# A change to a kernel

A Trainium2 kernel in raw Bass. Each change is traced through the code before it is run; then its result is given, and at the end why.

## The inputs

From the reference program:

~~~python
D_MODEL = 1024
BATCH = 1
SEQ = 512
DEPTH = 1
CHUNK = 64
MIX_WIDTH = D_MODEL
LRU_WIDTH = MIX_WIDTH // 2
ATT_WIDTH = MIX_WIDTH - LRU_WIDTH
LRU_BLOCKS = 8
LRU_BLOCK_W = LRU_WIDTH // LRU_BLOCKS
CONV_W = 4
LRU_C = 8.0
ATT_HEADS = 8
ATT_HEAD_DIM = ATT_WIDTH // ATT_HEADS
Q_BLOCK = 128
D_FF = -(-8 * D_MODEL // (3 * 256)) * 256
IN_COLS = 2 * LRU_WIDTH + 3 * ATT_WIDTH
EPS = 1e-6
GRID_W = 64
HEAD_DIM = 64
NA_HEADS = 8
NA_KH_MAX = 8
NA_KW = 16
NA_QBLK = 16
NA_BAND = 2 * NA_KW
NA_W = NA_HEADS * HEAD_DIM
GQA_HEADS = 8
GQA_KV_HEADS = 2
GQA_QBLK = 128
ROPE_THETA = 10000.0
GQA_Q_W = GQA_HEADS * HEAD_DIM
GQA_KV_W = GQA_KV_HEADS * HEAD_DIM
MEM_TOKENS = 256
MEM_HEADS = 4
MEM_HEAD_DIM = 128
MEM_W = MEM_HEADS * MEM_HEAD_DIM
N_BRANCH = 3
BRANCH_WIDTH = 512
GATE_W = N_BRANCH * D_MODEL
IN_W = 3 * NA_W + GQA_Q_W + 2 * GQA_KV_W + MEM_W + GATE_W
N_EXPERTS = 16
EC_CAPACITY_FACTOR = 2
D_FF_EXPERT = 1024
LN_EPS = 1e-5
RMS_EPS = 1e-6
NEG_INF = -1e30
def setup_inputs(seed=0):
    out = dict(first_inputs(seed))
    for name, value in second_inputs(seed + 1).items():
        if name != "x":
            out[name + "_2"] = value
    return out
def setup_inputs(seed=0):
    import zlib
    import numpy as np
    out = dict(_drawn_inputs(seed))
    spreads = {}
    factors = {'b_rg': 8.0,
     'b_ig': 8.0,
     'b_gate_2': 8.0,
     'na_rpb_2': 28.167,
     'gqa_q_gain_2': 8.0,
     'gqa_k_gain_2': 8.0,
     'ln2_b_2': 2.751}
    for name, (base, spread) in spreads.items():
        noise = np.random.default_rng([zlib.crc32(name.encode()), seed]).standard_normal(out[name].shape)
        drawn = base * np.exp(spread * noise) if base else spread * noise
        out[name] = __import__('jax').numpy.asarray(drawn.astype(out[name].dtype))
    for name, factor in factors.items():
        out[name] = (out[name] * factor).astype(out[name].dtype)
    return out
~~~

## The kernel

This version passes the check below. Parts that the changes do not touch are left out, as marked.

~~~python
from contextlib import ExitStack
import numpy as np
import concourse.bass as bass
from concourse import mybir
P = 128
S = 512
D = 1024
KT = D // P
TT = S // P
UC = 256
DFF = 2816
E = 16
CAP = 64
DFE = 1024
M = 256
QE = 4
RS = 13
EARLY = 2
HALVED = 4
AFTER_LOGITS = 30
IN_X = (22, 26)
ALPHA = 2.0 ** 0.25
NEG = -1e30
# ... lines 24 to 26 left out
ALU = mybir.AluOpType
ACT = mybir.ActivationFunctionType
AX = mybir.AxisListType.X
C_ID, C_LT, C_NEG, C_NAM, C_ONE, C_TC = 0, 128, 256, 384, 480, 608
C_EPS6, C_EPS5, C_COS, C_SIN, C_IOTA = 612, 613, 614, 742, 870
C_N1 = C_IOTA
C_N = C_IOTA + S
V_GMIX, V_GFFN, V_CW, V_CB, V_BRG, V_BIG, V_LAM, V_GLRU, V_GATT, V_BG, V_GQ = 0, 8, 16, 32, 36, 40, 44, 48, 52, 56, 80
V_N = 80 + 128
class Step:
    def __init__(self, kind, counts, after=None, kw=None, dst=None, src=None,
                 u=None, w=None, c0=0, K=KT, mode=None, evac=None, nt=S, row0=0, who=(), r0=0,
                 dh=None, dl=None, nf=0, T=TT, k0=0, cols=UC, scale=None, perm=False, f32=False, const=1.0, n0=0,
                 d=0, grow=None, rows=None,
                 att=None, h=0, half=0, n=0, hs=(), qt=(), nkt=(), a=None):
        self.kind, self.counts, self.after, self.kw, self.dst, self.src = kind, counts, after, kw, dst, src
# ... lines 43 to 51 left out
def number(plan):
    at = {}
    for st in plan:
        st.at = dict(at)
        for s, n in st.counts.items():
            at[s] = at.get(s, 0) + n
        st.end = dict(at)
    return at
def build(nc, x, w_in, w_out, w_ffn_in, w_ffn_out, mem, w_in2, w_memkv, w_branch, w_out2, w_router,
# ... lines 61 to 63 left out
    def at(name, kb, shape, dt=F32):
        return nc.alloc_sbuf_tensor_at(name, shape, dt, offset=base + int(kb * 1024), align_bytes=32)
    def sem(name):
        return ctx.enter_context(nc.semaphore(name))
    XH = at("XH", 0, [P, KT, S], F32R)
    XL = at("XL", 16, [P, KT, S], F32R)
    YSQ = at("YSQ", 24, [P, 4, S])
    X2T = at("X2T", 0, [P, KT, S])
    WH = at("WH", 32, [P, 2, KT * UC], F32R)
    WL = at("WL", 48, [P, 2, KT * UC], F32R)
    AH = at("AH", 64, [P, KT, S], F32R)
    AL = at("AL", 80, [P, KT, S], F32R)
    XN = at("XN", 64, [P, TT, D])
    MH = at("MH", 144.5, [P, KT, M], F32R)
    ML = at("ML", 152.5, [P, KT, M], F32R)
    LX = at("LX", 64, [P, 4, 3 + S])
    LTH = at("LTH", 64, [P, 4, S])
    LG = at("LG", 72.25, [P, 4, S])
    LC = at("LC", 80.5, [P, 4, S])
    LI = at("LI", 88.5, [P, 4, S])
    YL_ = at("YL_", 80.5, [P, 4, S])
    SE = at("SE", 64, [P, 2, 2, S])
    SK = at("SK", 72, [P, 2, 2, S])
    SC = at("SC", 201.5, [P, 2, S + 1])
    MSK = at("MSK", 205.5625, [P, S])
    SQ = at("SQ", 80, [P, P])
    YAL = at("YAL", 88.5, [P, 4, S], F32R)
    YH2 = at("YH2", 64, [P, 4, S], F32R)
    YL2 = at("YL2", 80, [P, 4, S], F32R)
    TMP = at("TMP", 189.5, [P, 4, S])
    VN = at("VN", 72, [P, TT, 512])
    GQT = at("GQT", 88, [P, TT, 512])
    R0 = 96.5
    LR = at("LR", R0 + 40, [P, 4, S])
    MEMT = at("MEMT", R0 + 40, [P, 2, D])
    RAW = at("RAW", R0, [P, 2, KT * UC])
    RING = [at(f"RING{i}", kb, [P, 2048]) for i, kb in enumerate((*(R0 + 8 * i for i in range(8)), 181.5, 189.5, 197.5, 56, 16))]
    ONCE = {n: [at(f"ONCE{n}{h}", kb, [P, 1024]) for h, kb in enumerate(kbs)]
            for n, kbs in ((15, (36, 28)), (34, (48, 52)), (AFTER_LOGITS, (24, 32)), (38, (40, 44)))}
    QT = at("QT", R0 + 16, [P, 4, S])
    KTT = at("KTT", R0 + 24, [P, 4, S])
    VT = at("VT", R0 + 32, [P, TT, 512])
    YAH = at("YAH", R0 + 40, [P, 4, S], F32R)
    FG = at("FG", R0 + 16, [P, 2, S])
    FP = at("FP", R0 + 20, [P, 2, S])
    VB = at("VB", R0 + 32, [P, 4, 2, 512])
    QG = at("QG", R0 + 16, [P, 4, S])
    KG = at("KG", R0 + 24, [P, 2, S])
    QM = at("QM", R0 + 32, [P, 4, S])
    RT = at("RT", R0 + 48, [P, 3, 640])
    GFIN = at("GFIN", R0 + 24, [P, D])
    LN1R = at("LN1R", 8, [P, 2, D])
    RES = at("RES", 64, [P, TT, D])
    LGP = at("LGP", 32, [P, S])
    SEL = at("SEL", 34, [P, E])
    LNC = at("LNC", 180.9375, [P, 2, KT])
    GT = [at(f"GT{i}", kb, [P, 2, 2, S]) for i, kb in enumerate((72, 88, R0 + 40))]
    MG = at("MG", R0 + 48, [P, KT, S])
    X = at("X", 160.5, [P, TT, D])
    ONCE.update({n: [X[:, 2 * i + h, :] for h in range(2)] for i, n in enumerate(IN_X)})
    B48 = at("B48", 160.5, [P, 8, 8, 48])
    CST = at("CST", 176.5, [P, C_N1])
    VEC = at("VEC", 180, [P, V_N])
    ST = at("ST", 181, [P, 128])
    MKT = at("MKT", 181.5, [P, 4, M])
    MV = at("MV", 185.5, [P, 2, 512])
    PB = at("PB", 189.5, [P, 2, 2, S])
    SN = PB[:, :, :, M:]
    PT = at("PT", 197.5, [P, 4, 256])
    KVT = at("KVT", 201.5, [P, TT, 256])
    BD = at("BD", 201.5, [P, 2, 4, P])
    YH3 = at("YH3", 160.5, [P, 4, S], F32R)
    YL3 = at("YL3", 168.5, [P, 4, S], F32R)
    RTOK = at("RTOK", 0, [P, TT, 34], F32R)
    SLOT = at("SLOT", 0.5625, [P, TT, E])
    CHO = at("CHO", 1, [P, 2, TT, E], F32R)
    CSUM = at("CSUM", 1.5, [P, 2, TT, E])
    LTR = at("LTR", 2, [P, P], F32R)
    ONR = at("ONR", 2.5, [P, P], F32R)
    GX = at("GX", 3, [P, 2, 34])
    THR = at("THR", 3.375, [32, 1])
    OHT = at("OHT", 4, [P, TT, QE * CAP], F32R)
    XS = [at(f"XS{i}", kb, [P, KT, QE, CAP]) for i, kb in enumerate((8, 48))]
    SS = at("SS", 24, [P, 2, S], F32R)
    HT = at("HT", 28, [P, 2, KT, P])
    SG = at("SG", 36, [P, DFE])
    YHM = at("YHM", 40, [P, D], F32R)
    YLM = at("YLM", 44, [P, D], F32R)
    YH7 = at("YH7", 8, [P, D], F32R)
    YL7 = at("YL7", 12, [P, D], F32R)
    JUNK = at("JUNK", 48, [P, 4, 512])
    IOTA = at("IOTA", 205.5, [P, S])
    GCOL = at("GCOL", 180.8125, [P, E // 2])
    ICOL = at("ICOL", 180.875, [P, E // 2])
    IDR = at("IDR", 180, [P, P], F32R)
    LN2R = at("LN2R", 0, [P, 2, D])
    AF = at("AF", 12, [32, 256])
    VAL = at("VAL", 14, [32, CAP])
    VSW = at("VSW", 14.25, [32, CAP])
    VMX = at("VMX", 14.5, [32, CAP])
    WR = at("WR", 34.25, [P, KT, 32])
    LGT = at("LGT", 15.5, [P, TT, E])
    X2H = at("X2H", 64, [P, TT, D], F32R)
    X2L = at("X2L", 80, [P, TT, D], F32R)
    ps = [ctx.enter_context(nc.psum_tensor(f"bank{i}", [P, 512], F32)) for i in range(8)]
    LIN, SB, TR, PV = ps[0:3], ps[3:5], ps[5:7], ps[7]
    TXB = [TR[0], TR[1], SB[0], SB[1]]
    ident = CST[:, C_ID:C_ID + P]
    ROWS = CST[0:16, C_LT:C_LT + 256]
# ... lines 173 to 175 left out
    def vec(c, n=1):
        return VEC[:, c:c + n]
    raw_in = [sem(f"raw_in{i}") for i in range(2)]
    names = """w_hi w_lo res evA evD act_hi act_lo tx_ps tx_hi tx_lo ms sd rc nrm conv gmm sig ysm w0_hi w0_lo
               lexp lgl lt lm2 lsq lin lrec ysq yn yhi ylo qk mx e_ab msk p tr ptA ptD pv o rope rxn rope_p
               ms_hi ms_lo saved band0 band1 x2h x2l lgp lgs afp af top ixp rtok cols colg rcp pn ohi t1A t1D wrp xt_ps xtA xtD lgc lg2 sq ass rat lrs asq arc fms fsd fnr ftn fnrm""".split()
    names.extend(["rms_q", "rsd_q"])
    s = {n: sem(n) for n in names}
# ... lines 184 to 186 left out
    xd = nc.dram_tensor("x_saved", (S, D), F32, kind="Internal").ap().rearrange("(t p) d -> p t d", p=P)
    win_rpb = nc.dram_tensor("win_rpb", (16, 120, 48), F32, kind="Internal").ap()
# ... lines 189 to 193 left out
    def wait(e, name, values, less=0):
        v = values.get(name, 0) - less
        if v > 0:
            e.wait_ge(s[name], v)
# ... lines 198 to 201 left out
    def add(kind, counts, **kw):
        st = Step(kind, counts, **kw)
        plan.append(st)
        return st
    def unit(w, c0, K, mode, evac, dst=None, src="x", nt=S, row0=0, k0=0, split=0, **kw):
        nres = {"F": 2, "T": nt // 256, "wide": TT}[mode]
        sh = []
        for r in range(nres):
            if evac == "ffn":
                sh.append("act" if r == 0 else "dve")
            elif evac in ("accX", "mixX", "branch"):
                sh.append("dve")
            elif evac in ("gate", "naq", "scaled"):
                sh.append("act")
            else:
# ... lines 217 to 228 left out
    def rest(st, now=None):
        now = now or range(len(st.now), len(st.who))
        sh = [st.who[r] for r in now]
        more = add("rest", dict(res=len(sh), evA=sh.count("act"), evD=sh.count("dve")), a=st)
        more.now = now
        return more
    def in_two(*args, first=1, **kw):
        made = []
        return [lambda: made.append(unit(*args, split=first, **kw)), lambda: rest(made[0])]
    def in_parts(*args, parts, **kw):
        made = []
        def part(i):
            return lambda: rest(made[0], range(i, i + 1)) if i else made.append(unit(*args, split=1, **kw))
        return [part(i) for i in range(parts)]
    def take_banks(st):
        for r in range(len(st.who)):
            b = (len(results) if not lin_of else lin_of[-1] + 1) % (2 if narrow else 3)
            prev_of.append(max((i for i, c in enumerate(lin_of) if c == b), default=None))
            lin_of.append(b)
            results.append((st, r))
    def tx(src, dh, dl, nf, T, scale=None, perm=False, f32=False, const=1.0, **kw):
        st = add("tx", dict(tx_ps=nf, tx_hi=nf, tx_lo=0 if f32 else nf), src=src, dh=dh, dl=dl, nf=nf,
                 T=T, scale=scale, perm=perm, f32=f32, const=const, n0=len(txs), kw=kw)
        txs.extend([st] * nf)
        return st
    def rms(src, dst, d, grow=None, **kw):
        return add("rms", dict(sd=TT, rc=TT, nrm=TT), src=src, dst=dst, d=d, grow=grow, kw=kw)
    atts = []
    def attention(kind, heads, halves, fill, after):
# ... lines 258 to 274 left out
        def w_step(i):
            add("W", dict(p=2), a=mine[i])
        def x_step(i):
            add("X", dict(p=2), a=mine[i])
        def n_step(i):
            mine[i].norm = add("N", dict(rcp=1, pn=1), a=mine[i])
        def fill_step(i):
            for f in fill.get(i, ()):
                f()
        def t_step(i):
            add("T", dict(tr=1), a=mine[i])
        def c_step(i):
            mine[i].c = add("C", dict(ptA=1, ptD=int(mine[i].nkt[1] > 2)), a=mine[i])
        def o_step(i):
            mine[i].o = add("O", dict(pv=1, o=1, ohi=1, sq=int(kind == "stick")), a=mine[i])
        turn = (((s_step, 0), (w_step, 0), (t_step, 1), (c_step, 1), (o_step, 2), (fill_step, 0)) if kind == "stick" else
                ((s_step, 0), (o_step, 3), (t_step, 2), (c_step, 2), (x_step, 0), (n_step, 1), (fill_step, 0)))
        for i in range(n + max(lag for _, lag in turn)):
            for f, lag in turn:
                if f is fill_step or 0 <= i - lag < n:
                    f(i - lag)
# ... lines 296 to 298 left out
    def memk(j):
        return lambda: unit(w_memkv[0], UC * j, KT, "F", "copy", dst=lambda r: MKT[:, 2 * j + r, :], src="m", nt=M)
    def memv(j):
        return lambda: unit(w_memkv[0], 512 + UC * j, KT, "T", "copy", dst=lambda r: MV[:, :, UC * j:UC * j + UC],
                            src="m", nt=M)
# ... lines 304 to 314 left out
    def lg(j):
        return unit(win, 512 + UC * j, KT, "F", "copy", dst=lambda r: LG[:, 2 * j + r, :])
# ... lines 317 to 322 left out
    def made(args, kw, now):
        return unit(*args, **kw) if now else (args, kw)
    def queries(j, now=True):
        return made((win, 1024 + UC * j, KT, "F", "scaled"), dict(dst=lambda r: QT[:, 2 * j + r, :], scale=0.125), now)
    def keys(j, now=True):
        return made((win, 1536 + UC * j, KT, "F", "copy"), dict(dst=lambda r: KTT[:, 2 * j + r, :]), now)
    def vals(j, now=True):
        return made((win, 2048 + UC * j, KT, "T", "copy"),
                    dict(dst=lambda r: VT[:, 2 * r:2 * r + 2, UC * j:UC * j + UC]), now)
# ... lines 332 to 340 left out
    def norm_sum():
        st = add("lnorm", dict(res=1, evA=1, lrs=1), after=qkv[1], who=["act"], r0=len(results))
        take_banks(st)
    def out_half(j, h, unit=unit, **kw):
        return unit(w_out[0], 512 * j, 4, "wide", "accX", src=("xl", "ya")[h], row0=512 * h, part=h, **kw)
    def halves(part):
        return in_two(*part[0], **part[1])
# ... lines 348 to 359 left out
    rms(X, XN, D, after=plan[-1])
# ... lines 361 to 373 left out
    def naq(j):
        return (win2, UC * j, KT, "F", "naq"), dict(dst=lambda r: QT[:, 2 * j + r, :])
    def nak(j):
        return (win2, 512 + UC * j, KT, "F", "copy"), dict(dst=lambda r: KTT[:, 2 * j + r, :])
    def nav(j):
        return (win2, 1024 + UC * j, KT, "T", "copy"), dict(dst=lambda r: VN[:, 2 * r:2 * r + 2, UC * j:UC * j + UC])
    def gqm(j):
        return (win2, 2304 + UC * j, KT, "F", "scaled"), dict(dst=lambda r: QM[:, 2 * j + r, :], scale=float(P) ** -0.5)
    def gate_home(g, j):
        return MG[:, 2 * j:2 * j + 2, :] if g == 0 else GT[(2 * g + j // 2 - 2) % 3][:, j % 2, :, :]
    def gate(g, j):
        return (win2, 2816 + D * g + UC * j, KT, "F", "gate"), dict(g=g, j=j)
    def branch(g, j):
        return (w_branch[0, g], UC * j, 4, "F", "branch"), dict(src=f"y{g}", g=g, j=j)
    def whole(part):
        args, kw = part
        return unit(*args, **kw)
    def pieces_of(*parts):
        return [f for args, kw in parts for f in in_two(*args, **kw)]
    bands = []
    def na_band():
        bands.append(add("band", {f"band{len(bands) // 4}": 16 * 4}, half=len(bands) // 4, h=len(bands) % 4))
# ... lines 396 to 398 left out
    def rope_tile(t):
        add("rope", dict(rope=1, rxn=1, rope_p=1), half=t, after=kvu)
# ... lines 401 to 430 left out
    def msplit(f0, n):
        add("msplit", dict(ms_hi=n, ms_lo=n), n0=f0, n=n)
# ... lines 433 to 464 left out
    SRC = {"x": (XH, XL), "xl": (XH[:, 0:4], XL[:, 0:4]), "ya": (YAH, YAL), "m": (MH, ML), "a": (AH, AL), "y0": (YH2, YL2), "y1": (YH3, YL3),
           "y2": (YH2, YL2)}
    def bank_free(e, st, n):
        if prev_of[n] is not None:
            evacuated(e, prev_of[n])
        if lin_of[n]:
            wait(e, "e_ab", st.at)
        if lin_of[n] == 2:
            wait(e, "mx", st.at)
            wait(e, "p", st.at)
    class Chain:
        def __init__(self, e, name):
            self.e, self.s, self.n = e, sem(name), 0
        def link(self, ins):
            ins.then_inc(self.s, 1)
            self.n += 1
            self.e.wait_ge(self.s, self.n)
        def sign(self, ins):
            ins.then_inc(self.s, 1)
            self.n += 1
            return self.n
        def need(self, value):
            self.e.wait_ge(self.s, value)
    def pieces(a, b):
        bank = TR[b][:, :].rearrange("p (k q) -> p k q", k=2)
        if a.nkt[0] >= 2 * b + 2:
            return [(PT[:, 2 * b:2 * b + 2, :], bank)]
        return [(PT[:, 2 * b, :], bank[:, 0, :])]
    score_banks, score_prev = [], []
    for a in atts:
        turn = [3, 4, 2]
        for j in range(2):
            b = turn[(2 * a.n + j) % len(turn)]
            score_prev.append(max((i for i, c in enumerate(score_banks) if c == b), default=None))
            score_banks.append(b)
    def score_bank(a, j):
        return ps[score_banks[2 * a.n + j]]
    def evacuated(e, n):
        a, d = res_shares[n]
        if a:
            e.wait_ge(s["evA"], a)
        if d:
            e.wait_ge(s["evD"], d)
# ... lines 508 to 520 left out
    def shaped(st, bank):
        if st.mode == "F":
            return bank[:, :st.nt]
        if st.mode == "wide":
            return bank[:, :]
        return bank[:, :].rearrange("p (t c) -> p t c", t=2)
# ... lines 527 to 539 left out
    def rope_views():
        return (RT[:, 0, :].rearrange("p (h c) -> p h c", h=10),
                RT[:, 1, :].rearrange("p (i h c) -> p i h c", i=2, h=10),
                RT[:, 2, :].rearrange("p (i h c) -> p i h c", i=2, h=10))
    def rotate(engine, link, t, two, i, factors, op):
        xn = rope_views()[0]
        for n, col in enumerate(factors):
            f = CST[:, col + 32 * t:col + 32 * t + 32].unsqueeze(1).to_broadcast([P, 10, 32])
            ins = engine.tensor_tensor(two[:, n], xn[:, :, n::2], f, ALU.mult)
        link(ins)
        q = GQT[:, t, :].rearrange("p (h c) -> p h c", h=8)
        engine.tensor_tensor(q[:, :, i::2], two[:, 0, 0:8], two[:, 1, 0:8], op)
        kk = KVT[:, t, 0:128].rearrange("p (h c) -> p h c", h=2)
        return engine.tensor_tensor(kk[:, :, i::2], two[:, 0, 8:10], two[:, 1, 8:10], op)
    def tokens_first(st, f, bank, dst):
        t, g = divmod(f, 2)
        return bank.rearrange("p (f c) -> p f c", c=P), dst[:, 4 * g:4 * g + 4, t * P:t * P + P]
    QUADS = E // QE
    ring_in = [sem(f"ring_in{i}") for i in range(RS)]
    once_in = {n: sem(f"once_in{n}") for n in ONCE}
    used_half = sem("used_half")
    row1_ps, spread1, row_ps, spread, resid, whole = (sem(n) for n in "row1_ps spread1 row_ps spread resid whole".split())
    (used, oht, ssr, gth, xsc, su, hm, tp, hc, yh, yl, sct, acc) = (
        sem(n) for n in "used oht ssr gth xsc su hm tp hc yh yl sct acc".split())
    GU = [LIN[0], LIN[1], LIN[2], PV]
    YB = [[LIN[2], PV] if g % 2 else SB for g in range(E // 2)]
    FB = [LIN[0:2], [LIN[2], PV], TR, SB]
    gu_v = w_gu[0].rearrange("e (k p) f -> p (e k) f", p=P)
    dn_v = w_down[0].rearrange("e (i p k) d -> p (e i) (k d)", k=2, p=P)
    todo = [(kind, 2 * q + i) for q in range(QUADS) for kind in "GD" for i in range(2)]
    order = [(kind, g, c) for kind, g in todo for c in range(16 if kind == "G" else 8)]
    chunks = len(order)
    done_at = {(kind, g): n + 1 for n, (kind, g, c) in enumerate(order)}
    ringed = [n for n in range(chunks) if n not in ONCE]
    place_of = {n: r for r, n in enumerate(ringed)}
    def ring_place(n):
        return place_of.get(n)
    def weight(n, f):
        r = ring_place(n)
        return ONCE[n][f // 1024][:, f % 1024:f % 1024 + 512] if r is None else RING[r % RS][:, f:f + 512]
    LAST = E // 2 - 1
    FIN = (0, 2, 3, 1)
    last_in = [sem(f"last_in{h}") for h in range(2)]
    row_half, fsc, fct = sem("row_half"), sem("fsc"), sem("fct")
    def scattered_last(t, h):
        return 7 + h if t == FIN[-1] else 3 * h + FIN.index(t) + 1
    def experts_sp(sp):
        def source(n):
            kind, g, c = order[n]
            if kind == "G":
                return gu_v[:, 8 * (2 * g + c % 2) + c // 2, :]
            return dn_v[:, (2 * g + c % 2) * 4 + c // 2, :]
        def load(n):
            src, r = source(n), ring_place(n)
            if r is not None:
                sp.dma_start(RING[r % RS][:, :], src).then_inc(ring_in[r % RS], 16)
                return
            for h in range(2):
                if n == AFTER_LOGITS and h:
                    sp.wait_ge(s["lg2"], 1)
                sp.dma_start(ONCE[n][h][:, :], src[:, 1024 * h:1024 * h + 1024]).then_inc(once_in[n], 16)
        wait(sp, "pv", total)
        for r in (2, 3, 4, 8, 9, 10):
            load(ringed[r])
        wait(sp, "ms_hi", total)
        wait(sp, "ms_lo", total)
        for r in (5, 6, 7):
            load(ringed[r])
        wait(sp, "w_lo", total)
        for r in (0, 1):
            load(ringed[r])
        wait(sp, "res", total)
        for n in (*ringed[RS - 2:RS], 15, 34, 38, AFTER_LOGITS):
            load(n)
        sp.wait_ge(s["x2l"], TT)
        sp.wait_ge(s["xt_ps"], KT)
        for n in IN_X:
            load(n)
        def slot_free(n):
            sp.wait_ge(used, ringed[ring_place(n) - RS] + 1)
        for n in range(0, HALVED, 2):
            for h in range(2):
                sp.wait_ge(*((used, n + 2) if h else (used_half, n // 2 + 1)))
                for r in (RS + n, RS + n + 1):
                    src, c = source(ringed[r]), slice(1024 * h, 1024 * h + 1024)
                    sp.dma_start(RING[r % RS][:, c], src[:, c]).then_inc(ring_in[r % RS], 16)
        for n in ringed[RS + HALVED:-2]:
            slot_free(n)
            load(n)
        for h in range(2):
            for n in (chunks - 2, chunks - 1):
                if h == 0:
                    slot_free(n)
                src = dn_v[:, (2 * LAST + n % 2) * 4 + 3, :].rearrange("p (k d) -> p k d", k=2)
                slot = RING[ring_place(n) % RS][:, :].rearrange("p (k d) -> p k d", k=2)
                c = slice(512 * h, 512 * h + 512)
                sp.dma_start(slot[:, :, c], src[:, :, c]).then_inc(last_in[h], 16)
        both, left, right = slice(0, D), slice(0, 512), slice(512, D)
        for done, n, t, c in ((s["fnr"], 1, 0, both), (s["fnr"], 2, 3, both), (s["fnr"], 3, 2, left),
                              (s["fnrm"], 1, 1, left), (s["fnrm"], 2, 1, right), (s["fnr"], 4, 2, right)):
            sp.wait_ge(done, n)
            sp.dma_start(out[0].rearrange("(t p) d -> t p d", p=P)[t][:, c], X[:, t, c]).then_inc(out_in, 16)
        sp.wait_ge(out_in, 16 * 6)
    def experts_pool(pool, link):
# ... lines 644 to 653 left out
        for t in range(TT):
            nc.gpsimd.tensor_tensor(RES[:, t, :], RES[:, t, :], LN1R[:, 1, :], ALU.add).then_inc(resid, 1)
        for i, t in enumerate(FIN):
            pool.wait_ge(s["x2h"], TT + i + 1)
            nc.gpsimd.tensor_tensor(X2L[:, t, :], X[:, t, :], X2H[:, t, :].bitcast(F32),
# ... lines 659 to 665 left out
    def experts_act(act, chain):
        A = nc.scalar.activation
# ... lines 668 to 692 left out
        def outputs(g):
            act.wait_ge(s["colg"], g // 2 + 1)
            if g and g < LAST:
                act.wait_ge(sct, 8 * g)
            dst = YH7 if g == LAST else YHM
            for h in range(2):
                if g == LAST:
                    act.wait_ge(row_half, h + 1)
                A(dst[:, 512 * h:512 * h + 512], YB[g][h][:, :], ACT.Copy, scale=GCOL[:, g:g + 1]).then_inc(yh, 1)
        def residual_rows(q):
            act.wait_ge(row1_ps, q + 1)
            A(LN1R[:, q // 2, 512 * (q % 2):512 * (q % 2) + 512], LIN[q % 2][:, :], ACT.Copy,
              scale=ALPHA).then_inc(spread1, 1)
        def rows_spread(q):
            act.wait_ge(row_ps, q + 1)
            A(LN2R[:, q // 2, 512 * (q % 2):512 * (q % 2) + 512], TR[1][:, :], ACT.Copy).then_inc(spread, 1)
        def tokens(p, batches):
            for d in (2 * j + i for j in batches for i in range(2)):
                act.wait_ge(gth, KT * p + d + 1)
                bank = SB[d % 2][:, 0:QE * CAP]
                A(XS[p % 2][:, d, :, :], bank.rearrange("p (e c) -> p e c", e=QE), ACT.Identity,
                  scale=LNC[:, 0, d:d + 1], bias=LNC[:, 1, d:d + 1]).then_inc(xsc, 1)
        def gated(g):
            act.wait_ge(used, done_at["G", g])
            if g:
                act.wait_ge(tp, 2 * g)
            for h in range(2):
                A(SG[:, 512 * h:512 * h + 512], GU[h][:, :], ACT.Silu).then_inc(su, 1)
        def hidden(g):
            for i in range(2):
                act.wait_ge(tp, 2 * g + i + 1)
                A(HT[:, g % 2, 4 * i:4 * i + 4, :], TR[i][:, :].rearrange("p (f s) -> p f s", s=P),
                  ACT.Copy).then_inc(hc, 1)
        tokens(0, range(4))
        for kind, g in todo:
            if kind == "D":
                if g == 1:
                    tokens(1, range(1))
                if g == LAST - 3:
                    for q in range(4):
                        residual_rows(q)
                if g == LAST:
                    act.preload_act_table_set("sqrt_and_others")
                else:
                    act.wait_ge(used, done_at["D", g])
                outputs(g)
                continue
            if g == 2:
                tokens(1, range(1, 4))
            if g % 2 and 1 < g < LAST:
                tokens(g // 2 + 1, range(4))
            if g == LAST:
                A(IDR[:, :], ident, ACT.Copy)
                for t in FIN:
                    act.wait_ge(whole, t + 1)
                    A(X2H[:, t, :], X[:, t, :], ACT.Copy).then_inc(s["x2h"], 1)
                for q in range(4):
                    rows_spread(q)
            gated(g)
            hidden(g)
        def root(t):
            act.wait_ge(s["fms"], (0, 3, 1).index(t) + 1)
            A(ST[:, 4 + t:5 + t], ST[:, 97 + 2 * t:98 + 2 * t], ACT.Sqrt,
              bias=CST[:, C_EPS5:C_EPS5 + 1]).then_inc(s["fsd"], 1)
        def scaled(t, turn):
            act.wait_ge(fct, turn)
            A(X[:, t, :], X[:, t, :], ACT.Copy, scale=ST[:, 8 + t:9 + t]).then_inc(s["ftn"], 1)
        mean, part, square = ST[:, 100:101], ST[:, 72:74], ST[:, 74:77]
        for h in range(2):
            act.wait_ge(fsc, scattered_last(2, h))
            ins = A(JUNK[:, h, :], FB[2][h][:, :], ACT.Identity, scale=1.0 / D, accum_out=part[:, h:h + 1])
        chain.link(ins)
        chain.link(A(mean, part[:, 0:1], ACT.Identity, bias=part[:, 1:2]))
        root(0)
        for h in range(2):
            ins = A(JUNK[:, 2 + h, :], FB[2][h][:, :], ACT.Square, scale=-1.0, bias=mean, accum_out=square[:, h:h + 1])
        chain.link(ins)
        chain.link(A(square[:, 2:3], square[:, 0:1], ACT.Identity, bias=square[:, 1:2]))
        A(ST[:, 6:7], square[:, 2:3], ACT.Sqrt, scale=1.0 / D, bias=CST[:, C_EPS5:C_EPS5 + 1]).then_inc(s["fsd"], 1)
        scaled(0, 1)
        root(3)
        scaled(3, 2)
        scaled(2, 3)
        root(1)
    def experts_dve(dve, chain):
        V, link = nc.vector, chain.link
        for k in range(1, KT, 2):
            dve.wait_ge(s["xt_ps"], k + 1)
            V.tensor_scalar(X2T[:, k, :], TX8[k][:, :], LNC[:, 0, k:k + 1], LNC[:, 1, k:k + 1], ALU.mult,
                            ALU.add).then_inc(s["xtD"], 1)
        dve.wait_ge(s["lg2"], 1)
        lg = LIN[0][:, 0:TT * E].rearrange("p (t e) -> p t e", e=E)
        link(V.tensor_reduce(ST[:, 0:4], lg, AX, ALU.max))
        V.tensor_tensor(LGT[:, :, :], lg, ST[:, 0:4].unsqueeze(2).to_broadcast([P, TT, E]),
                        ALU.subtract).then_inc(s["lgs"], 1)
        dve.wait_ge(s["afp"], 1)
        link(V.tensor_reduce(ST[:, 4:8], LGT[:, :, :], AX, ALU.add))
        link(V.reciprocal(ST[:, 8:12], ST[:, 4:8]))
        V.tensor_tensor(LGT[:, :, :], LGT[:, :, :], ST[:, 8:12].unsqueeze(2).to_broadcast([P, TT, E]),
                        ALU.mult).then_inc(s["af"], 1)
        dve.wait_ge(s["ixp"], 1)
        found = SB[0][0:32, 0:256]
        for i in range(CAP // 8):
            r = slice(8 * i, 8 * i + 8)
            link(V.max(VAL[:, r], found))
            if i < CAP // 8 - 1:
                link(V.match_replace(AF[:, :], VAL[:, r], found, -1.0))
                found = AF[:, :]
        link(V.stream_shuffle(VSW[:, :], VAL[:, :], [(i + E) % 32 for i in range(32)]))
        link(V.tensor_tensor(VMX[:, :], VAL[:, :], VSW[:, ::-1], ALU.max))
        V.tensor_reduce(THR[:, :], VMX[:, :], AX, ALU.min).then_inc(s["top"], 1)
        dve.wait_ge(s["rtok"], 1)
        V.tensor_tensor(RTOK[:, :, 1 + E:1 + 2 * E], LGT[:, :, :], RTOK[:, :, 1:1 + E].bitcast(F32),
                        ALU.subtract).then_inc(s["rtok"], 1)
        dve.wait_ge(s["ixp"], 2)
        least = LIN[1][:, 0:E].unsqueeze(1).to_broadcast([P, TT, E])
        V.tensor_tensor(CHO[:, 0], LGT[:, :, :], least, ALU.is_gt)
        V.tensor_tensor(CHO[:, 1], LGT[:, :, :], least, ALU.is_equal).then_inc(s["top"], 1)
        dve.wait_ge(s["ixp"], 3)
# ... lines 812 to 815 left out
        def one_hot_tokens(p):
            for u in range(0, TT, 2):
                V.tensor_tensor(OHT[:, u:u + 2, :].rearrange("p t (e c) -> p t e c", c=CAP),
                                SLOT[:, u:u + 2, QE * p:QE * p + QE].unsqueeze(3).to_broadcast([P, 2, QE, CAP]),
                                IOTA[:, 1:1 + CAP].unsqueeze(1).unsqueeze(1).to_broadcast([P, 2, QE, CAP]),
                                ALU.is_equal).then_inc(oht, 1)
        def slot_columns(p):
            dve.wait_ge(s["cols"], p + 1)
            link(V.tensor_copy(GX[:, :, :], TR[1][:, 0:68].rearrange("p (j c) -> p j c", j=2)))
            V.tensor_copy(ICOL[:, 2 * p:2 * p + 2], GX[:, :, 0])
            for e in range(2):
                half = slice(CAP * e, CAP * e + CAP)
                gx = GX[half, :, :].rearrange("p j c -> p (j c)")
                c = 1 + QE * p + e
                ins = V.tensor_tensor(GCOL[half, 2 * p:2 * p + 2], gx[:, c:c + 37:36], gx[:, c + E:c + E + 37:36],
                                      ALU.add)
            ins.then_inc(s["colg"], 1)
            dve.wait_ge(s["colg"], p + 1)
        one_hot_tokens(0)
        slot_columns(0)
        def outputs(g):
            hi, lo = (YH7, YL7) if g == LAST else (YHM, YLM)
            for h in range(2):
                dve.wait_ge(yh, 2 * g + h + 1)
                c = slice(512 * h, 512 * h + 512)
                V.scalar_tensor_tensor(lo[:, c], YB[g][h][:, :], GCOL[:, g:g + 1],
                                       hi[:, c].bitcast(F32), ALU.mult, ALU.subtract).then_inc(yl, 1)
        def accumulate(g, k):
            dve.wait_ge(sct, 8 * g + k + 1)
            xs = X[:, k // 2, 512 * (k % 2):512 * (k % 2) + 512]
            if g == 0:
                V.tensor_copy(xs, TR[k % 2][:, :]).then_inc(acc, 1)
            else:
                V.tensor_tensor(xs, TR[k % 2][:, :], xs, ALU.add).then_inc(acc, 1)
        def gated(g):
            for h in range(2):
                dve.wait_ge(su, 2 * g + h + 1)
                sg = SG[:, 512 * h:512 * h + 512]
                V.tensor_tensor(sg, GU[2 + h][:, :], sg, ALU.mult).then_inc(hm, 1)
        def slots_of(g):
            V.tensor_scalar(SS[:, g % 2, :], IOTA[:, :], ICOL[:, g:g + 1], None, ALU.is_equal).then_inc(ssr, 1)
        for idx, (kind, x) in enumerate(todo):
            if kind == "G":
                if x == 2:
                    slot_columns(1)
                gated(x)
                if x % 2 and 1 < x < LAST:
                    slot_columns(x // 2 + 1)
                if x % 2 == 0 and x < LAST - 1:
                    dve.wait_ge(gth, KT * (x // 2 + 1))
                    one_hot_tokens(x // 2 + 1)
            else:
                outputs(x)
                if x < LAST - 1:
                    for k in range(2 * TT):
                        accumulate(x, k)
                if x == LAST - 2:
                    dve.wait_ge(acc, 8 * x + 8)
                    for t in range(TT):
                        dve.wait_ge(resid, t + 1)
                        V.tensor_tensor(X[:, t, :], X[:, t, :], RES[:, t, :], ALU.add).then_inc(whole, 1)
            if idx + 1 < len(todo) and todo[idx + 1][0] == "D":
                slots_of(todo[idx + 1][1])
        def moments(t):
            for h in range(2):
                dve.wait_ge(fsc, scattered_last(t, h))
                ins = V.bn_stats(ST[:, 48 + 12 * t + 6 * h:54 + 12 * t + 6 * h], FB[t][h][:, :])
            link(ins)
            V.bn_aggr(ST[:, 96 + 2 * t:98 + 2 * t],
                      ST[:, 48 + 12 * t:60 + 12 * t].rearrange("p (i c) -> p i c", i=2)).then_inc(s["fms"], 1)
            dve.wait_ge(s["fms"], (0, 3, 1).index(t) + 1)
        def centred(t, turn):
            for h in range(2):
                c = slice(512 * h, 512 * h + 512)
                dst = FB[t][h][:, :] if t == FIN[-1] else X[:, t, c]
                ins = V.scalar_tensor_tensor(dst, FB[t][h][:, :], ST[:, 96 + 2 * t:97 + 2 * t], LN2R[:, 0, c],
                                             ALU.subtract, ALU.mult)
            link(ins)
            dve.wait_ge(s["fsd"], turn)
            return V.reciprocal(ST[:, 8 + t:9 + t], ST[:, 4 + t:5 + t])
        dve.wait_ge(spread, 4)
        moments(0)
        centred(0, 1).then_inc(fct, 1)
        moments(3)
        centred(3, 3).then_inc(fct, 1)
        centred(2, 2).then_inc(fct, 1)
        moments(1)
        link(centred(1, 4))
        for h in range(2):
            c = slice(512 * h, 512 * h + 512)
            V.scalar_tensor_tensor(X[:, 1, c], FB[1][h][:, :], ST[:, 9:10], LN2R[:, 1, c],
                                   ALU.mult, ALU.add).then_inc(s["fnrm"], 1)
    def experts_pe(pe):
        T = nc.tensor
        for name in ("o", "p", "ptA", "ptD", "tx_hi", "tx_lo"):
            wait(pe, name, total)
        def transposed(k, t):
            return T.transpose(TX8[k][:, t * P:t * P + P], X[:, t, k * P:k * P + P], ident)
        def features_made(k):
            pe.wait_ge(s["xtD" if k % 2 else "xtA"], k // 2 + 1)
        for t in range(TT - 1):
            pe.wait_ge(s["t1A"], t + 1)
            for k in range(4):
                transposed(k, t)
        for name in ("evA", "evD"):
            wait(pe, name, total)
        for k in range(4, KT - 1):
            for t in range(TT - 1):
                transposed(k, t)
        pe.wait_ge(s["t1D"], 1)
        for k in range(KT - 1):
            transposed(k, TT - 1).then_inc(s["xt_ps"], 1)
        features_made(0)
        for t in range(TT):
            ins = transposed(KT - 1, t)
        ins.then_inc(s["xt_ps"], 1)
        pe.wait_ge(s["wrp"], 1)
        for k in range(KT):
            features_made(k)
            g = slice(32 * (k % 4), 32 * (k % 4) + 32)
            ins = T.matmul(PV[g, :], WR[:, k, :], X2T[:, k, :], start=k < 4, stop=k >= 4)
        ins.then_inc(s["lgp"], 1)
        pe.wait_ge(s["lgc"], 1)
        for t in range(TT):
            ins = T.matmul(LIN[0][:, E * t:E * t + E], LGP[:, t * P:t * P + P], SEL[:, :], start=True, stop=True)
        ins.then_inc(s["lg2"], 1)
# ... lines 942 to 980 left out
        def columns(p, scattered):
            if scattered:
                pe.wait_ge(acc, scattered)
            for j in range(2):
                for t in range(TT):
                    ins = T.matmul(TR[1][:, 34 * j:34 * j + 34], OHT[:, t, P * j:P * j + P], RTOK[:, t, :],
                                   start=t == 0, stop=t == TT - 1)
            ins.then_inc(s["cols"], 1)
        def scatter(g, k):
            t, c = slice(k // 2 * P, k // 2 * P + P), slice(512 * (k % 2), 512 * (k % 2) + 512)
            if k == 0:
                pe.wait_ge(yh, 2 * g + 2)
                pe.wait_ge(yl, 2 * g + 2)
                pe.wait_ge(ssr, g + 1)
            if k == 1:
                pe.wait_ge(s["colg"], min(g // 2 + 2, QUADS) if g > 1 else 1)
            if k >= 2:
                pe.wait_ge(acc, 8 * g + k - 1)
            T.matmul(TR[k % 2][:, :], SS[:, g % 2, t], YHM[:, c], start=True, stop=False)
            T.matmul(TR[k % 2][:, :], SS[:, g % 2, t], YLM[:, c], start=False, stop=True).then_inc(sct, 1)
        def residual(t):
            pe.wait_ge(s["x2h"], TT + FIN.index(t) + 1)
            pe.wait_ge(s["x2l"], TT + FIN.index(t) + 1)
            for h in range(2):
                c = slice(512 * h, 512 * h + 512)
                T.matmul(FB[t][h][:, :], IDR[:, :], X2H[:, t, c], start=True, stop=False)
                T.matmul(FB[t][h][:, :], IDR[:, :], X2L[:, t, c], start=False, stop=False)
        def late_scatter(g, t, halves=(0, 1)):
            hi, lo = (YH7, YL7) if g == LAST else (YHM, YLM)
            for h in halves:
                c = slice(512 * h, 512 * h + 512)
                T.matmul(FB[t][h][:, :], SS[:, g % 2, t * P:t * P + P], hi[:, c], start=False, stop=False)
                ins = T.matmul(FB[t][h][:, :], SS[:, g % 2, t * P:t * P + P], lo[:, c], start=False, stop=g == LAST)
                if g == LAST:
                    ins.then_inc(fsc, 1)
        def hidden(g, scattered):
            pe.wait_ge(hm, 2 * g + 2)
            if scattered:
                pe.wait_ge(acc, scattered)
            for f in range(KT):
                c = slice(f // 2 * 2 * P + f % 2, f // 2 * 2 * P + 2 * P, 2)
                ins = T.transpose(TR[f // 4][:, f % 4 * P:f % 4 * P + P], SG[:, c], ident)
                if f % 4 == 3:
                    ins.then_inc(tp, 1)
        def spread_row(bank, first, landed):
            for h in range(2):
                r = first + h
                ins = T.matmul(bank[:, 256 * h:256 * h + 256], ident[0:16, r:r + 1].to_broadcast([16, P]), ROWS[:, :],
                               start=True, stop=True)
            ins.then_inc(landed, 1)
        def landed(n):
            r = ring_place(n)
            if r is None:
                pe.wait_ge(once_in[n], 32)
            elif n < chunks - 2:
                pe.wait_ge(ring_in[r % RS], 16 * (r // RS + 1 + (r >= RS and r % RS < HALVED)))
# ... lines 1037 to 1081 left out
        for n, (kind, x, c) in enumerate(order):
# ... lines 1083 to 1096 left out
            if c % 2:
# ... lines 1098 to 1104 left out
                    pe.wait_ge(hc, 2 * x + 4)
                    columns(x // 2 + 1, 8 * scattered)
                if (kind, x) == ("D", LAST - 3) and c in (1, 5):
                    for h in range(2):
                        if c == 1:
                            pe.wait_ge(rows2_in, 16)
                            pe.wait_ge(su, 2 * LAST - 2)
                        else:
                            pe.wait_ge(spread1, h + 1)
                        spread_row(LIN[h], 4 * (c // 4) + 2 * h, row1_ps)
                if (kind, x) == ("G", LAST) and c > 8:
                    q = c // 2 - 4
                    if q:
                        pe.wait_ge(spread, q)
                    else:
                        pe.wait_ge(acc, 8 * scattered)
                        pe.wait_ge(hc, 2 * LAST)
                    spread_row(TR[1], 8 + 2 * q, row_ps)
                if prev and prev[0] == "D" and prev[1] < LAST - 1 and c < 7:
                    if c == 1:
                        pe.wait_ge(hc, 4 * (prev[1] // 2 + 1))
                    for k in ((0, 1, 2), (3, 4, 5), (6, 7))[c // 2]:
                        scatter(prev[1], k)
                    scattered = prev[1] + 1
                if (kind, x) == ("D", LAST - 1):
                    if c == 1:
                        pe.wait_ge(su, E)
                        residual(0)
                    if c == 5:
                        pe.wait_ge(hc, E)
                        pe.wait_ge(spread, 4)
                        residual(2)
                if (kind, x) == ("D", LAST):
                    if c == 1:
                        pe.wait_ge(ssr, LAST)
                        pe.wait_ge(yh, 2 * LAST)
                        pe.wait_ge(yl, 2 * LAST)
                        late_scatter(LAST - 1, 0)
                    if c == 3:
                        residual(3)
                        late_scatter(LAST - 1, 2)
        late_scatter(LAST - 1, 3)
        pe.wait_ge(ssr, E // 2)
        for h in range(2):
            pe.wait_ge(yh, E - 1 + h)
            pe.wait_ge(yl, E - 1 + h)
            for t in FIN[:-1]:
                late_scatter(LAST, t, (h,))
        residual(FIN[-1])
        late_scatter(LAST - 1, FIN[-1])
        late_scatter(LAST, FIN[-1])
    block = ctx.enter_context(nc.Block())
    xv = x[0].rearrange("(t p) d -> t p d", p=P)
    @block.sync
    def _(sp):
        for t in range(TT):
            sp.dma_start(X[:, t, :], xv[t]).then_inc(x_in[t], 16)
        for st in plan:
            if st.kind == "unit":
                u, K = st.u, st.K
                if u >= 2:
                    sp.wait_ge(s["w_lo"], u - 1)
                if u == 1:
                    sp.wait_ge(raw_in[0], 32)
                dst = RAW[:, u % 2, :K * st.cols].rearrange("p (k c) -> p k c", c=st.cols)
                if st.evac == "ffn":
                    for g in range(2):
                        src = st.w[:, g * DFF + st.c0:g * DFF + st.c0 + P].rearrange("(k p) c -> p k c", p=P)
                        sp.dma_start(dst[:, :, g * P:g * P + P], src).then_inc(raw_in[u % 2], 16)
                else:
                    src = st.w[st.row0:st.row0 + K * P, st.c0:st.c0 + st.cols].rearrange("(k p) c -> p k c", p=P)
                    for h in range(2):
                        kk = slice(h * K // 2, (h + 1) * K // 2)
                        sp.dma_start(dst[:, kk, :], src[:, kk, :]).then_inc(raw_in[u % 2], 16)
                if u == 1:
                    sp.dma_start(MEMT[:, :, :], mem[0].rearrange("(t p) d -> p t d", p=P)).then_inc(mem_in, 16)
                    for a, b in ((C_LT, C_ONE), (C_COS, C_N1)):
                        sp.dma_start(CST[:, a:b], consts[:, a:b]).then_inc(late_in, 16)
            elif st is router:
                experts_sp(sp)
    @block.gpsimd
    def _(pool):
        pool_chain = Chain(pool, "pool_chain")
        pool.memset(BD[:, :, :, :], 0.0).then_inc(bd0, 1)
        pool.wait_ge(bd0, 1)
        pool.wait_ge(raw_in[0], 32)
# ... lines 1191 to 1253 left out
    def _(act):
        chain = Chain(act, "act_chain")
        link = chain.link
        A = nc.scalar.activation
# ... lines 1258 to 1263 left out
        def split_hi(u):
            if u >= len(units) or u in begun:
                return
            begun.add(u)
            n = units[u].K * units[u].cols
            act.wait_ge(raw_in[u % 2], 32 * (u // 2 + 1))
            if u >= 2:
                act.wait_ge(s["res"], units[u - 1].r0)
            if u == 0:
                A(WH[:, 0, :n // 2], RAW[:, 0, :n // 2], ACT.Copy).then_inc(s["w0_hi"], 1)
                return
            A(WH[:, u % 2, :n], RAW[:, u % 2, :n], ACT.Copy).then_inc(s["w_hi"], 1)
        def evacuate(st, now):
# ... lines 1277 to 1282 left out
            for r in now.now:
# ... lines 1284 to 1298 left out
                elif st.evac == "naq":
                    ins = A(st.dst(r).rearrange("p (b c r) -> p r b c", b=4, c=16),
                            bank[:, :].rearrange("p (r b c) -> p r b c", r=8, b=4), ACT.Copy, scale=0.125)
                elif st.evac == "scaled":
                    ins = A(st.dst(r), bank[:, :], ACT.Copy, scale=st.kw["scale"])
                else:
                    ins = A(st.dst(r), shaped(st, bank), ACT.Copy)
                ins.then_inc(s["evA"], 1)
        def pre_scores(a):
            n = a.n
            if n == 0:
                act.wait_ge(s["lrec"], 1)
            for j in range(2):
                nk = a.nkt[j] * P
                if n >= 2:
                    act.wait_ge(s["p"], 2 * n + j - 3)
                act.wait_ge(s["qk"], 2 * n + j + 1)
                A(SK[:, n % 2, j, :nk], score_bank(a, j)[:, :nk], ACT.Sigmoid, scale=-1.0)
                A(SE[:, n % 2, j, :nk], score_bank(a, j)[:, :nk], ACT.Sigmoid).then_inc(s["e_ab"], 1)
        def exponentials(a):
            n = a.n
            if n >= 2:
                act.wait_ge(s["tr"], n - 1)
                wait(act, "rcp", a.at, 1)
            for j in range(2):
                nk = a.nkt[j] * P
                act.wait_ge(s["mx"], a.at.get("mx", 0) + j + 1)
                c = 2 * (n % 2) + j
                src = SN[:, n % 2, j, :] if a.att == "na" else score_bank(a, j)[:, :nk]
                A(PB[:, n % 2, j, :nk], src, ACT.Exp, bias=ST[:, 16 + c:17 + c],
                  accum_out=ST[:, 20 + c:21 + c]).then_inc(s["p"], 1)
# ... lines 1330 to 1456 left out
    def _(dve):
        chain = Chain(dve, "dve_chain")
        link = chain.link
        V = nc.vector
# ... lines 1461 to 1522 left out
        def deviation(t):
            dve.wait_ge(s["sd"], ln1.at.get("sd", 0) + t + 1)
            link(V.reciprocal(ST[:, 8 + t:9 + t], ST[:, 4 + t:5 + t]))
            V.tensor_scalar(ST[:, 12 + t:13 + t], ST[:, 96 + 2 * t:97 + 2 * t], ST[:, 8 + t:9 + t], -1.0,
                            ALU.mult, ALU.mult).then_inc(s["rc"], 1)
# ... lines 1528 to 1574 left out
        def output(a):
            n = a.n
            src, hi, lo = features(a)
            dve.wait_ge(s["ohi"], a.o.end["ohi"])
            if a.att == "stick":
                V.scalar_tensor_tensor(lo, src, vec(V_GATT + a.h), hi.bitcast(F32), ALU.mult,
                                       ALU.subtract).then_inc(s["o"], 1)
                return
            V.tensor_tensor(lo, src, hi.bitcast(F32), ALU.subtract).then_inc(s["o"], 1)
        def reciprocals(st):
            n = st.a.n
            c = 2 * (n % 2)
            dve.wait_ge(s["p"], 2 * n + 2)
            wait(dve, "pn", st.at, 1)
            V.reciprocal(ST[:, 24 + c:26 + c], ST[:, 20 + c:22 + c]).then_inc(s["rcp"], 1)
        def rope(st):
            H = 10
# ... lines 1592 to 1758 left out
    def _(pe):
        T = nc.tensor
        pe.wait_ge(consts_in, 32)
        def product(st, now):
# ... lines 1763 to 1774 left out
            if st.evac == "branch":
                wait(pe, "o", y_done[st.kw["g"]].end)
            i0 = plan.index(st)
            fresh = plan[i0 - 1] if i0 else None
            by_tiles = fresh is txx and st.mode == "T"
# ... lines 1780 to 1794 left out
            def tile_there(k):
                if step_by and k not in waited and k >= step_by[2]:
                    waited.add(k)
                    pe.wait_ge(step_by[0], step_by[1] + k - step_by[2])
# ... lines 1799 to 1832 left out
        def banks_idle(st):
            for name in ("ptA", "ptD", "tx_hi", "tx_lo", "sig"):
                wait(pe, name, st.at)
# ... lines 1836 to 1848 left out
        def scores(a, j):
            q, kk = qk(a, j)
            o = score_bank(a, j)[:, 0:a.nkt[j] * P]
            if a.att == "na":
                o = o.rearrange("p (r c) -> p r c", r=8)
            score_bank_free(pe, a, j)
            T.matmul(o, q, kk, start=True, stop=True).then_inc(s["qk"], 1)
        def square_sum(a):
            c = 256 + 4 * a.h + a.qt[0]
            pe.wait_ge(s["sq"], a.n + 1)
            return T.matmul(PV[:, c:c + 1], SQ[:, :], ones[:, 0:1], start=True, stop=True)
        def values(a, j, kt):
            h = a.hs[j]
            if a.att == "stick":
                return VT[:, kt, 64 * h:64 * h + 64]
            if a.att == "na":
                return VB[:, a.qt[j], kt, 64 * h:64 * h + 64]
            if a.att == "gqa":
                return KVT[:, kt, 128 + 64 * (h // 4):192 + 64 * (h // 4)]
            return MV[:, kt, P * h:P * h + P]
# ... lines 1869 to 1994 left out
def kernel(**inputs):
# ... lines 1996 to 1998 left out
    def cols(v):
        return v.reshape(-1, P).T
    conv = a["conv_w"][0].reshape(4, 4, P).transpose(2, 1, 0).reshape(P, 16)
    vecs = np.concatenate(
        [cols(a["norm_mix"]), cols(a["norm_ffn"]), conv, cols(a["conv_b"]), cols(a["b_rg"]), cols(a["b_ig"]),
         cols(a["lru_lambda"]), cols(a["norm_lru_out"]), cols(a["norm_att_out"]), cols(a["b_gate_2"]),
         np.tile(a["gqa_q_gain_2"], (P, 1)), np.tile(a["gqa_k_gain_2"], (P, 1))], axis=1)
# ... lines 2006 to 2014 left out
    args = {k: nc.dram_tensor(k, v.shape, F32, kind="ExternalInput").ap() for k, v in arrays.items()}
    args["out"] = nc.dram_tensor("out", (1, S, D), F32, kind="ExternalOutput").ap()
# ... lines 2017 to 2019 left out
~~~

## The check

Each version is built for the chip and then run in the instruction-level simulator with its race detector on. The run must end, and the outputs must be finite and agree with the reference within bounds. A version can fail by a data race, a semaphore race, a deadlock, NaN or inf, wrong values, a read of memory that it has not written, or a refusal by the build. The simulator fills memory that was never written with NaN and refuses most reads of bytes that still belong to an earlier tile. The race detector takes semaphore waits and drains, with what follows from them, as order. Queue order serves between TensorE's matmuls and transposes, except in the row-tile case below; on another engine it does not order a compute instruction's write after an earlier compute instruction's read, whatever the distance. It also counts as data races, when nothing orders them, two engines on one PSUM bank and 32-partition quadrant, reads included; two matmuls from different row tiles of one tiling mode into one bank and quadrant; and two Pool instructions in which different Q7 cores both read or both write the same 16 partitions, the cores being counted from each operand's start partition. A wait on an engine's compute instruction covers its earlier compute instructions. Most reads of SBUF or PSUM bytes last written under another tensor's name are refused, padding included.

## Change 1, to the kernel above

~~~diff
--- before.py
+++ after.py
@@ -578,11 +578,11 @@
         r = ring_place(n)
         return ONCE[n][f // 1024][:, f % 1024:f % 1024 + 512] if r is None else RING[r % RS][:, f:f + 512]
     LAST = E // 2 - 1
-    FIN = (0, 2, 3, 1)
+    FIN = (0, 3, 2, 1)
     last_in = [sem(f"last_in{h}") for h in range(2)]
     row_half, fsc, fct = sem("row_half"), sem("fsc"), sem("fct")
     def scattered_last(t, h):
-        return 7 + h if t == FIN[-1] else 3 * h + FIN.index(t) + 1
+        return 2 * FIN.index(t) + h + 1
     def experts_sp(sp):
         def source(n):
             kind, g, c = order[n]
@@ -758,19 +758,19 @@
             act.wait_ge(fct, turn)
             A(X[:, t, :], X[:, t, :], ACT.Copy, scale=ST[:, 8 + t:9 + t]).then_inc(s["ftn"], 1)
         mean, part, square = ST[:, 100:101], ST[:, 72:74], ST[:, 74:77]
+        root(0)
+        scaled(0, 1)
         for h in range(2):
             act.wait_ge(fsc, scattered_last(2, h))
             ins = A(JUNK[:, h, :], FB[2][h][:, :], ACT.Identity, scale=1.0 / D, accum_out=part[:, h:h + 1])
         chain.link(ins)
         chain.link(A(mean, part[:, 0:1], ACT.Identity, bias=part[:, 1:2]))
-        root(0)
+        root(3)
         for h in range(2):
             ins = A(JUNK[:, 2 + h, :], FB[2][h][:, :], ACT.Square, scale=-1.0, bias=mean, accum_out=square[:, h:h + 1])
         chain.link(ins)
         chain.link(A(square[:, 2:3], square[:, 0:1], ACT.Identity, bias=square[:, 1:2]))
         A(ST[:, 6:7], square[:, 2:3], ACT.Sqrt, scale=1.0 / D, bias=CST[:, C_EPS5:C_EPS5 + 1]).then_inc(s["fsd"], 1)
-        scaled(0, 1)
-        root(3)
         scaled(3, 2)
         scaled(2, 3)
         root(1)
@@ -897,9 +897,10 @@
         moments(0)
         centred(0, 1).then_inc(fct, 1)
         moments(3)
-        centred(3, 3).then_inc(fct, 1)
-        centred(2, 2).then_inc(fct, 1)
+        centred(3, 2).then_inc(fct, 1)
         moments(1)
+        dve.wait_ge(s["fsd"], 3)
+        centred(2, 3).then_inc(fct, 1)
         link(centred(1, 4))
         for h in range(2):
             c = slice(512 * h, 512 * h + 512)
@@ -1140,16 +1141,20 @@
                         pe.wait_ge(yh, 2 * LAST)
                         pe.wait_ge(yl, 2 * LAST)
                         late_scatter(LAST - 1, 0)
-                    if c == 3:
-                        residual(3)
-                        late_scatter(LAST - 1, 2)
-        late_scatter(LAST - 1, 3)
         pe.wait_ge(ssr, E // 2)
-        for h in range(2):
+        def last_scatter(t, h):
             pe.wait_ge(yh, E - 1 + h)
             pe.wait_ge(yl, E - 1 + h)
-            for t in FIN[:-1]:
-                late_scatter(LAST, t, (h,))
+            late_scatter(LAST, t, (h,))
+        residual(3)
+        last_scatter(0, 0)
+        late_scatter(LAST - 1, 3)
+        last_scatter(0, 1)
+        for h in range(2):
+            last_scatter(3, h)
+        late_scatter(LAST - 1, 2)
+        for h in range(2):
+            last_scatter(2, h)
         residual(FIN[-1])
         late_scatter(LAST - 1, FIN[-1])
         late_scatter(LAST, FIN[-1])
~~~

### Trace

1. Hunks in order.
- a. `FIN` becomes (0,3,2,1): order of the X2H, X2L writes and the waits in `residual`; semaphores x2h, x2l, `whole`.
- b. `scattered_last` becomes `2*FIN.index(t)+h+1`: waits on fsc.
- c. ScalarE tail: `root(0)`, `scaled(0,1)` move to the front, `root(3)` moves before the Squares; fsd, fms, fct, ftn; banks FB[2]=TR.
- d. VectorE tail: new fsd turns, `moments(1)` before `centred(2,..)`, new `dve.wait_ge(s["fsd"], 3)`.
- e. TensorE: `residual(3)` and `late_scatter(LAST-1, 2)` leave the loop; new order after it; banks FB[0]=ps0,1, FB[1]=ps2,7, FB[2]=ps5,6, FB[3]=ps3,4.

2. FIN against x2h, x2l. ScalarE: `for t in FIN: act.wait_ge(whole, t + 1)` then copies X2H[t]. New counts: t0→5, t3→6, t2→7, t1→8. `whole` rises in t order to 4, with no wait on x2h. `residual(t)` waits `TT + FIN.index(t) + 1`, the same numbers. Pool: `for i, t in enumerate(FIN): pool.wait_ge(s["x2h"], TT + i + 1)` follows the same FIN. `residual(2)` now needs 7 rather than 6; the copies precede `gated(LAST)`, so they are in reach. The rest of experts_pool and the PE weight loop are left out.

3. fsc counts. Only `g == LAST` increments. New PE order: (0,0)→1, (0,1)→2, (3,0)→3, (3,1)→4, (2,0)→5, (2,1)→6, (1,0)→7, (1,1)→8. The formula gives t0: 1,2; t3: 3,4; t2: 5,6; t1: 7,8. All eight match.

4. Accumulation per bank. Does every bank still see `start=True` first and all terms?
- FB[0]: residual(0) and late_scatter(6,0) in the loop, then the two last halves.
- FB[3]: residual(3), late_scatter(6,3), last halves.
- FB[2]: residual(2) in the loop, late_scatter(6,2), last halves.
- FB[1]: unchanged at the end.
`last_scatter(0,0)` sits between residual(3) and late_scatter(6,3) but targets ps0 with `start=False`. The Trainium skill, "PSUM — Partial Sum Buffer", states that only a first_mm matmul clears bits, in its own bank. Every group is complete.

5. Are banks free for the moved matmuls? `residual(3)` writes SB, which is YB[6], read by `outputs(6)` on both engines. The waits `pe.wait_ge(yh, 2 * LAST)` and `yl` at 14, at c == 1, still come earlier. `late_scatter(6, ·)` reads YHM, YLM, SS[:,0]; `outputs(7)` writes YH7, YL7 and `slots_of(7)` writes SS[:,1], so the later reads meet no overwrite. FB[1]=YB[7]: `last_scatter(0,1)` waits yh and yl at 16 before `residual(1)`. The removed `c == 3` block held only residual's own waits, which travel with it.

6. fsd, fms, fct, ftn sequence and cycles. ScalarE fsd order: root(0)→1, root(3)→2, the `ST[:, 6:7]` Sqrt→3, root(1)→4. VectorE turns: centred(0,1), (3,2), (2,3), (1,4) agree. fms: moments 0,3,1 → 1,2,3, as `(0, 3, 1).index(t) + 1` expects. fct: 0,3,2 → 1,2,3, matching scaled(0,1), (3,2), (2,3). ftn order stays 0,3,2, so fnr and the output DMAs see the same order.
Run: moments(0) after fsc 2; root(0); centred(0); scaled(0); moments(3) after fsc 4, fms 2; ScalarE sums after fsc 6, root(3) gives fsd 2; centred(3) ends, fct 2; moments(1) after fsc 8, fms 3; Sqrt gives fsd 3 with no VectorE wait before it beyond fms 2; centred(2); scaled(3), scaled(2), root(1). TensorE waits on nothing from this tail. No cycle forms.

7. Banks ps5, ps6 between ScalarE and VectorE. ScalarE reads FB[2] in the Identity and Square passes; `centred(2, ·)` reads FB[2] and `mean` = `ST[:, 100:101]`. Before, the order came through fsd 3 inside centred(3,3), given by root(3) after the Squares. fsd 3 is the Sqrt after the Squares, and a wait on an engine's compute instruction covers its earlier compute instructions. This also carries fsc 6 to VectorE. Closed by that line.

8. JUNK against pending readers. `JUNK` is at 48 KiB, [P,4,512] fp32, 48–56 KiB. The sharers are XS[1], WL and ONCE[34]. The JUNK writes still wait on fsc (now 5, 6), matmuls after the whole weight loop. RING11 starts at 56 KiB. The same-engine rewrites go to distinct slices. No new overlap.

9. ST columns. moments(t) writes `48+12t .. 60+12t`: t0 48–59, t1 60–71, t3 84–95; bn_aggr writes 96–97, 98–99, 102–103. ScalarE uses 72–76, 100, 4–7. Does moving `moments(1)` up collide? 60–71 and 98–99 touch none of them. root(t) writes ST[4+t], read by the reciprocal after `wait_ge(fsd, turn)`. root(0) moves forward past the fsc wait: ST[:,4] was last read by the router's reciprocal, and root(0) waits fms 1, a later VectorE instruction, which covers it. ST[8:9] is read by scaled(0) after fct 1.

10. X[:,t] writes by `centred`. Is X[t] still being read? Readers are the X2H copy and Pool's X2L subtract. centred(0) follows fsc 2, after residual(0) waited x2h and x2l at 5. centred(3) follows fsc 4, after residual(3) waited for 6. centred(2) follows fsd 3 ← fsc 6 ← residual(2), waited for 7. X[:,1] is written after fsc 8, behind residual(1). scaled(t) reads X[t] after fct, raised by the reciprocal after `link(ins)`. `scaled(0,1)` now comes earlier, still behind fct 1.

11. Two engines on one bank while TensorE continues. moments(0) waits fsc 1 then reads ps0 while TensorE writes ps3,4 and ps1; nothing writes ps0 after fsc 1. moments(3) reads ps3 after fsc 3, when TensorE next writes ps4, then ps5,6. ScalarE reads ps5 after fsc 5 while TensorE writes ps6; `late_scatter(6,2)` finished both halves before. centred(1,4) writes FB[1] on VectorE after moments(1), ordered by `link` and the fms wait; ScalarE last read those banks in outputs(7), ahead of fsc 7.

12. Semaphore ambiguity. fsd has one producer in this tail, in queue order, and fsc, fct, fms likewise one each. The increments of fsd are not chained any differently in kind from before: each follows a wait on VectorE or a link. Waits of value n are met by a fixed n-th increment on one engine. The activation functions are the same set of calls, only reordered, so no operand is new.

13. Weighing. Counts, accumulation order, bank ownership and values all close on printed lines, and no fault was found. The riskiest new access is `centred(2, 3)` reading ps5, ps6 and `mean` after ScalarE's passes, closed by `dve.wait_ge(s["fsd"], 3)`. The remaining risk lies in the omitted Pool and TensorE lines, should they depend on the old FIN. The version is expected to pass.

Verdict before the run: it passes the check (chance of passing: 85 in 100).

### Result

The version passed the check.

## Why change 1 passed

A near version failed with a data race:

~~~text
PsumBankConflict: PSUM bank conflict (core 0): DVE READ(bank5) and the earlier Activation READ(bank5) both use PSUM bank 5, partitions 0-31, and nothing orders them: the earlier instruction is Activation instruction #691 and engine DVE is only synchronized with Activation instructions through #690.
Prior Instruction I-2781 : ACT Activation out=[dt.float32@JUNK_153_set+1024:[[2048, 128], [1, 512]], dt.float32@ST_126_set+74:[[128, 128], [1, 1]]] in=[dt.float32@bank5_set:[[512, 128], [1, 512]], dt.float32@ST_126_set+100:[[128, 128], [1, 1]], -1, 0] func=ActivationFunctionType.Square 
[cut]
~~~

From that version to this one:

~~~diff
--- before.py
+++ after.py
@@ -892,6 +892,4 @@
                                              ALU.subtract, ALU.mult)
             link(ins)
-            return inverse(t, turn) if turn else None
-        def inverse(t, turn):
             dve.wait_ge(s["fsd"], turn)
             return V.reciprocal(ST[:, 8 + t:9 + t], ST[:, 4 + t:5 + t])
@@ -901,7 +899,7 @@
         moments(3)
         centred(3, 2).then_inc(fct, 1)
-        centred(2, None)
         moments(1)
-        inverse(2, 3).then_inc(fct, 1)
+        dve.wait_ge(s["fsd"], 3)
+        centred(2, 3).then_inc(fct, 1)
         link(centred(1, 4))
         for h in range(2):
~~~

The weak place is FB[2] = TR (banks 5 and 6), read by ScalarE's Square passes and by VectorE's `centred(2, ·)`. The deciding rule is in the message and in the Trainium skill, "PSUM — Partial Sum Buffer": two engines on one bank and quadrant can collide when nothing orders them, reads included.

In the original kernel `centred(3, 3)` waited for fsd 3 from `root(3)`, issued after the Squares, and that protected `centred(2, 2)`. The change moves `root(3)` ahead of the Squares, so its fsd 2 no longer covers them. The new `dve.wait_ge(s["fsd"], 3)` before `centred(2, 3)` restores the order: fsd 3 is the Sqrt into `ST[:, 6:7]`, which follows both Squares.

The near version issued `centred(2, None)` directly after `centred(3, 2)` and waited for fsd 3 only later, in `inverse(2, 3)`. Its message names I-2781, the Square reading bank5 into JUNK+1024 (slice 2) with accumulator ST+74, so h = 0. It is Activation #691, and DVE was synchronized only through #690, the instruction before it, which in the printed order is `root(3)`, the source of the fsd 2 that `centred(3, 2)` waits for. The message is cut before the DVE reader, but after that wait the only printed VectorE read of bank 5 is the h = 0 `scalar_tensor_tensor` of `centred(2, None)`. The skill page reports such a pair raising `PSUM_COLLISION` on trn2, mostly with wrong data; no chip run of either version is shown.

The trace in hindsight. Step 7 decided it, naming `dve.wait_ge(s["fsd"], 3)`.

Step 9 is false in "ScalarE uses 72–76, 100, 4–7": `root` also reads columns 97, 103, 99 and `scaled` reads 8, 11, 10. Column 99 is written by `moments(1)`; the fms 3 wait in `root(1)` orders that read.

Step 4 is false in "only a first_mm matmul clears bits": the page it cites adds that a 1- or 2-byte PE transpose clears them whatever its flag. The printed tail has no transpose.

Steps 2 and 6 rested on left-out Pool lines (x2l, fnr), steps 2 and 8 on the left-out weight loop. The pass settles those doubts for the simulator.

To carry over. When a reordering moves an increment of a counting semaphore ahead of that engine's PSUM reads, list the accesses that its count used to cover. Check that each other engine's read of the same bank still waits, before the read, on a count raised after them.
